# A change to a kernel

A Trainium2 kernel in raw Bass. Each change is traced through the code before it is run; then its result is given, and at the end why.

## The inputs

From the reference program:

~~~python
D_MODEL = 1024
BATCH = 1
SEQ = 256
DEPTH = 1
GRID_W = 64
CTX_LEN = 256
HEAD_DIM = 64
N_Q_HEADS = 8
N_KV_HEADS = 2
Q_GROUP = N_Q_HEADS // N_KV_HEADS
ATT_Q_W = N_Q_HEADS * HEAD_DIM
ATT_KV_W = N_KV_HEADS * HEAD_DIM
Q_BLOCK = 128
ROPE_THETA = 10000.0
ROPE_AXIS_DIM = HEAD_DIM // 2
HY_W = D_MODEL // 4
HY_ORDER = 2
HY_SHORT = 3
HY_BANDS = 16
HY_EMB = 2 * HY_BANDS + 1
HY_FFN = 64
HY_DECAY_TARGET = 1e-2
HY_DECAY_SHORT_PCT = 0.3
HY_DECAY_LONG_PCT = 1.5
FN_GROUPS = 4
FN_GROUP_W = D_MODEL // 16
FN_W = FN_GROUPS * FN_GROUP_W
MIX_W = ATT_Q_W + HY_W + FN_W
N_BRANCH = 3
OFF_Q = 0
OFF_K = OFF_Q + ATT_Q_W
OFF_V = OFF_K + ATT_KV_W
OFF_HY = OFF_V + ATT_KV_W
OFF_FN = OFF_HY + (HY_ORDER + 1) * HY_W
OFF_GATE = OFF_FN + FN_W
IN_W = OFF_GATE + N_BRANCH * D_MODEL
N_EXPERTS = 16
EXPERT_FF = 2 * D_MODEL
CAPACITY_FACTOR = 2
EPS = 1e-6
DEPTH_2 = 2
PLE_DIM = 256
D_MIX = D_MODEL
MLA_HEADS = 8
MLA_NOPE = 64
MLA_ROPE = 32
MLA_V = 64
Q_LORA = 256
KV_LORA = 128
def setup_inputs(seed=0):
    out = dict(first_inputs(seed))
    for name, value in second_inputs(seed + 1).items():
        if name != "x":
            out[name + "_2"] = value
    return out
def setup_inputs(seed=0):
    import zlib
    import numpy as np
    out = dict(_drawn_inputs(seed))
    spreads = {}
    factors = {'norm1_g': 5.089,
     'norm2_g': 5.782,
     'q_gain': 8.0,
     'k_gain': 8.0,
     'hy_short_b': 6.568,
     'hy_f_b1': 5.246,
     'hy_f_b2': 4.217,
     'hy_f_freq': 8.0,
     'q_norm_2': 7.341,
     'kv_norm_2': 3.752,
     'group_out_norm_2': 3.273}
    for name, (base, spread) in spreads.items():
        noise = np.random.default_rng([zlib.crc32(name.encode()), seed]).standard_normal(out[name].shape)
        drawn = base * np.exp(spread * noise) if base else spread * noise
        out[name] = jnp.asarray(drawn.astype(out[name].dtype))
    for name, factor in factors.items():
        out[name] = (out[name] * factor).astype(out[name].dtype)
    return out
~~~

## The kernel

This version passes the check below. Parts that the changes do not touch are left out, as marked.

~~~python
import math
from contextlib import ExitStack
import numpy as np
import concourse.bass as bass
from concourse import mybir
EPS = 1e-6
TAU = 2.0 * math.pi
C1 = 6.28125
C2 = float(np.float32(round((TAU - C1) * 2.0**21) / 2.0**21))
C3 = float(np.float32(TAU - C1 - C2))
MAGIC = 12582912.0
SLOTS = 6
class Queue:
    def __init__(self, engine, sem, chained):
        self.engine, self.sem, self.chained, self.n, self.seen = engine, sem, chained, 0, {}
    def wait(self, *marks):
        for mark in marks:
            if mark is not None and self.seen.get(mark[0].num, 0) < mark[1]:
                self.seen[mark[0].num] = mark[1]
                self.engine.wait_ge(mark[0], mark[1])
    def do(self, fn, *marks, mark=True):
        self.wait(*marks)
        if self.chained:
            self.wait((self.sem, self.n))
        instruction = fn(self.engine)
# ... lines 26 to 30 left out
def program(nc, D, out):
# ... lines 32 to 37 left out
    with ctx:
        scope = [ctx]
        def sb(name, shape, dt=f32):
            return scope[-1].enter_context(nc.sbuf_tensor(name, shape, dt))
# ... lines 42 to 44 left out
        dve = Queue(nc.vector, sem("s_dve"), True)
        act = Queue(nc.scalar, sem("s_act"), True)
        pool = Queue(nc.gpsimd, sem("s_pool"), True)
        s_out = sem("s_out")
        PS = ctx.enter_context(nc.psum_tensor("PS", [128, 8, 512], f32))
        ring = sb("ring", [128, SLOTS, 2048])
        XN = sb("XN", [128, 2, 1024])
        T1 = sb("T1", [128, 1024])
        T2 = sb("T2", [128, 1024])
        SS = sb("SS", [128, 2, 512])
# ... lines 55 to 61 stand in the diff
        l_masks = l_pT = l_late
        def const(name, t=None):
            d = D[name]
            if t is None:
                t = sb("c_" + name, list(d.shape), d.dtype)
            s = sem("l_" + name)
            nc.scalar.dma_start(t[tuple(slice(None) for _ in d.shape)], d).then_inc(s, 16)
            return t, (s, 16)
        ident, l_id = const("ident")
# ... lines 71 to 73 left out
        gT = sb("c_gT", [128, 86])
# ... lines 75 to 84 left out
        mix = sb("mix", [128, 8, 256])
        ctx_t, l_ctx = const("ctx_t", mix[:, :, :].rearrange("p (m a) b -> p m (a b)", m=2))
# ... lines 87 to 101 left out
        gT, l_gT = const("gT", gT)
# ... lines 103 to 105 left out
        class Item:
            def __init__(self, src, shape):
                self.n = len(items)
                self.src = src
                self.free = None
                slot = self.n % SLOTS
                size = int(np.prod(shape))
                flat = ring[:, slot, 0:size]
                self.dst = flat if len(shape) == 1 else flat.rearrange("p (a b) -> p a b", a=shape[0])
                self.ap = self.dst
                self.mark = (s_ring[slot], 16 * (self.n // SLOTS + 1))
                items.append(self)
        def item(name, i, shape=None):
            src = D[name][i]
            return Item(src, list(src.shape[1:]) if shape is None else shape)
        XT = sb("XT", [128, 8, 256])
        XT2 = sb("XT2", [128, 8, 256])
# ... lines 123 to 127 left out
        PT = sb("PT", [128, 2, 512])
        QT = sb("QT", [128, 8, 256])
        KT = XT2
        VV = sb("VV", [128, 4, 128])
        AT = sb("AT", [128, 2, 512])
        QK = AT[:, :, :].rearrange("p m (h d) -> p m h d", h=8)
        def V(fn, *w):
            return dve.do(fn, *w)
        def A(fn, *w):
            return act.do(fn, *w)
        def G(fn, *w):
            return pool.do(fn, *w)
        def mm(o, l, r, start, stop, *w, mark=False, skip=False):
            return pe.do(lambda e: e.matmul(o, l, r, start=start, stop=stop, skip_group_check=skip),
                         *w, mark=mark)
        def tr(o, i, *w, mark=False):
            n = i.shape[0]
            return pe.do(lambda e: e.transpose(o, i, ident[0:n, 0:n]), *w, mark=mark)
        free = [[] for _ in range(8)]
        def take(b):
            pe.wait(*free[b])
            free[b] = []
        def copy(q, o, i, *w):
            if q is act:
                return A(lambda e: e.activation(o, i, ACT.Copy), *w)
            return V(lambda e: e.tensor_copy(o, i), *w)
# ... lines 154 to 162 left out
        def rstd(col, n, width, after, scale=1.0):
            s = stat[:, col:col + n]
            v = stat[:, col + 32:col + 32 + n]
            t = stat[:, col + 64:col + 64 + n]
            G(lambda e: e.tensor_scalar(v, s, 1.0 / width, EPS, ALU.mult, ALU.add), after)
            p = G(lambda e: e.tensor_tensor(s, v, mhalf[:, 0:n], ALU.pow), g_half)
            V(lambda e: e.tensor_tensor(t, s, s, ALU.mult), p)
            V(lambda e: e.tensor_tensor(t, t, v, ALU.mult))
            V(lambda e: e.tensor_scalar(t, t, -0.5 * scale, 1.5 * scale, ALU.mult, ALU.add))
            return V(lambda e: e.tensor_tensor(s, s, t, ALU.mult))
        def normalise(src, *w, o=None):
            o = XN if o is None else o
            for m in range(2):
                a = A(lambda e, m=m: e.activation(T1[:, :], src[:, m, :], ACT.Square,
                                                  accum_out=stat[:, m:m + 1]), *w)
# ... lines 178 to 181 left out
        def turned(src, dst, n, banks, marks, sc=None, sh=None, extra=()):
            done = []
            for k0 in range(0, n, 2):
                b = banks[(k0 // 2) % len(banks)]
                take(b)
                ks = range(k0, min(k0 + 2, n))
                for k in ks:
                    for m in range(2):
                        t = tr(PS[:, b, (k % 2) * 256 + m * 128:(k % 2) * 256 + m * 128 + 128],
                               src[:, m, k * 128:k * 128 + 128], l_id, *marks, mark=(k == ks[-1] and m == 1))
                step()
                for k in ks:
                    o, i = dst[:, k, :], PS[:, b, (k % 2) * 256:(k % 2) * 256 + 256]
                    q = (dve, act)[(k0 // 2) % 2]
                    if sc is None:
                        d = copy(q, o, i, t, *extra)
                    else:
                        d = affine(q, o, i, sc(k), None if sh is None else sh(k), t, *extra)
                    free[b].append(d)
                done.append(d)
            return done[-2:]
# ... lines 203 to 206 left out
        queue = []
        side = []
        def step(n=1):
            for _ in range(n):
                if side and next(side[0], None) is None:
                    side.pop(0)
                while queue and next(queue[0], None) is None:
                    queue.pop(0)
# ... lines 215 to 217 left out
        def drain():
            while queue or side:
                step()
# ... lines 221 to 264 left out
        HR = HRI[:, 0, :, :]
        HI = HRI[:, 1, :, :]
# ... lines 267 to 337 left out
        for half, src, mk in ((0, XT, m_xT), (1, XT2, m_cT)):
# ... lines 339 to 344 left out
        it.free = kv_last
# ... lines 346 to 376 left out
        def hy_work(n):
# ... lines 378 to 380 left out
            for i in range(2):
                for k in range(8):
                    t = mm(PS[:, b, i * 256:i * 256 + 256], it.ap[:, k, i * 128:i * 128 + 128], XT[:, k, :],
                           k == 0, k == 7, it.mark, mark=(k == 7))
                    if k == 3 or (k == 7 and i == 0):
                        yield 1
            it.free = t
            yield 1
            d = copy(dve, HP[:, :, 1:257], PS[:, b, :].rearrange("p (a b) -> p a b", a=2), t, g0)
# ... lines 390 to 398 left out
            yield 1
            take(b)
            for i in range(2):
                for m in range(2):
                    t = tr(PS[:, b, m * 256 + i * 128:m * 256 + i * 128 + 128], HS[:, n % 2, i, m * 128:m * 128 + 128],
                           d, mark=(i == 1 and m == 1))
            t_u[n % 2] = t
            yield 1
            d = copy(act, U[:, :, n * 256:n * 256 + 256], PS[:, b, :].rearrange("p (m c) -> p m c", m=2), t)
# ... lines 408 to 410 left out
        def fn_work():
            it = item("wfn", 0)
            take(7)
            for m in range(2):
                for k in range(8):
                    t = mm(PS[:, 7, m * 256:m * 256 + 256], XT[:, k, m * 128:m * 128 + 128], it.ap[:, k, :],
                           k == 0, k == 7, it.mark, mark=(k == 7))
                    if k == 3 or (k == 7 and m == 0):
                        yield 1
            it.free = t
            yield 1
            d = copy(act, fx, PS[:, 7, :].rearrange("p (a b) -> p a b", a=2), t)
            free[7].append(d)
            d_fx.append(d)
        def head_norm(src, o, nh, hd, col, gain, scale, *w):
            for m in range(2):
                a = A(lambda e, m=m: e.activation(T1[:, 0:nh * hd].rearrange("p (h d) -> p h d", h=nh),
                                                  src(m), ACT.Square), *w)
                a = V(lambda e, m=m: e.tensor_reduce(stat[:, col + m * nh:col + m * nh + nh],
                                                     T1[:, 0:nh * hd].rearrange("p (h d) -> p h d", h=nh), X, ALU.add), a)
                act.wait(a)
                step()
            r = rstd(col, 2 * nh, hd, a, scale)
            for m in range(2):
                V(lambda e, m=m: e.tensor_tensor(
                    o(m), src(m), stat[:, col + m * nh:col + m * nh + nh].unsqueeze(2).to_broadcast([128, nh, hd]),
                    ALU.mult), *w)
                r = V(lambda e, m=m: e.tensor_tensor(
# ... lines 439 to 445 stand in the diff
            t = tmp[:, 0:nh * hd].rearrange("p (h d) -> p h d", h=nh)
            V(lambda e: e.tensor_tensor(first(t), second(o), first(s).to_broadcast([128, nh, hd // 2]), ALU.mult))
            V(lambda e: e.tensor_tensor(second(t), first(o), second(s).to_broadcast([128, nh, hd // 2]), ALU.mult))
            V(lambda e: e.tensor_tensor(o, o, c.to_broadcast([128, nh, hd]), ALU.mult))
            return V(lambda e: e.tensor_tensor(o, o, t, ALU.add))
        g0 = G(lambda e: e.memset(HP[:, :, 0:1], 0.0), *m_xT)
        g0 = G(lambda e: e.memset(HP[:, :, 257:258], 0.0))
        queue.append(hy_work(0))
        queue.append(hy_work(1))
        queue.append(hy_work(2))
        queue.append(fn_work())
        ev2 = XT2[:, 4:8, :].rearrange("p (i a) b -> p i (a b)", i=2)
        queue.append(after_side())
        for n in range(12):
            queue.append(gate_work(n))
            if n < 8:
                queue.append(mod_work(n + 4, ev2, {4: 0, 5: 0, 10: 1, 11: 1}.get(n + 4)))
        even = lambda a: a[:, :, 0::2]
        odd = lambda a: a[:, :, 1::2]
        kn = SS[:, 0, :].rearrange("p (t h d) -> p t h d", t=4, h=2)
        kv_ps = PS[:, 4:6, :].rearrange("p a (m c) -> p (a m) c", m=2)
        vv = VV[:, :, 0:128]
        d_v = V(lambda e: e.tensor_copy(vv, kv_ps[:, :, 128:256]), kv_last)
        k_ps = lambda t: kv_ps[:, t, 0:128].rearrange("p (h d) -> p h d", h=2)
        head_norm(lambda m: k_ps(m), lambda m: kn[:, m], 2, 64, 0, small[:, 64:128], 1.0, kv_last, d_v)
# ... lines 471 to 476 stand in the diff
        q_ps = lambda m: PS[:, m, :].rearrange("p (h d) -> p h d", h=8)
        d_q = head_norm(q_ps, lambda m: QK[:, m, :, 0:64], 8, 64, 0, small[:, 0:64], 0.125, q_last)
        free[0] += [d_q]
        free[1] += [d_q]
        for m in range(2):
            d_q = rope(QK[:, m, :, 0:64], m, 8, ropeA[:, m, 0, :], ropeA[:, m, 1, :], even, odd, T2)
        def heads_T(src, dst, nh, hd, mark_in, banks=(0, 1)):
            done = []
            for h2 in range(0, nh, 2):
                b = banks[(h2 // 2) % 2]
                take(b)
                for i in range(2):
                    for m in range(2):
                        t = tr(PS[0:hd, b, i * 256 + m * 128:i * 256 + m * 128 + 128], src(m, h2 + i),
                               l_id, mark_in, mark=(i == 1 and m == 1))
                step()
                d = copy((dve, act)[(h2 // 2) % 2], dst[0:hd, h2:h2 + 2, :].rearrange("p a b -> p (a b)"),
                         PS[0:hd, b, :], t)
                free[b].append(d)
                done.append(d)
            return done[-2:]
        marks = []
        kt1 = KT[0:64, 0:4, :].rearrange("p (g a) b -> p g (a b)", g=2)
        take(0)
        take(1)
        for g in range(2):
            for t4 in range(4):
                t = tr(PS[0:64, g, t4 * 128:t4 * 128 + 128], kn[:, t4, g, :], l_id, d_k, mark=(t4 == 3))
            d = copy((dve, act)[g], kt1[:, g, :], PS[0:64, g, :], t)
            free[g].append(d)
# ... lines 507 to 527 stand in the diff
                        SS[:, b, :].rearrange("p (h w) -> p h w", h=nh),
                        PS[:, b, :].rearrange("p (h w) -> p h w", h=nh),
                        mask.unsqueeze(1).to_broadcast([128, nh, w]), ALU.add), t,
                        st[g - 2].get("e") if g > 1 else None)
                    free[b].append(t)
                r = V(lambda e: e.tensor_reduce(nm[:, b, 0:nh], src.rearrange("p (h w) -> p h w", h=nh), X,
                                                ALU.max, negate=True), t, st[g - 2].get("e") if g > 1 else None)
# ... lines 535 to 541 stand in the diff
                    free[b].append(x)
            def turn(g):
                b = g % 2
                take(2 + b)
                for i in range(4):
                    t = tr(PS[:, 2 + b, i * 128:i * 128 + 128], PB[:, b, i * 128:i * 128 + 128], st[g]["e"],
                           mark=(i == 3))
                st[g]["t"] = t
                d = copy((dve, act)[b], PT[:, b, :], PS[:, 2 + b, :], t, st[g - 2].get("p") if g > 1 else None)
# ... lines 551 to 564 stand in the diff
                    step(steps)
                if 0 < g <= n:
                    turn(g - 1)
                    step(steps)
# ... lines 569 to 590 stand in the diff
                for k in range(2):
                    for m in range(2):
                        t = mm(PS[:, i, k * 256:k * 256 + 256], dft[:, i, m, k * 128:k * 128 + 128], z(m),
                               m == 0, m == 1, *w, mark=True)
            step(3)
            zs = [PS[:, i, :].rearrange("p (k c) -> p k c", k=2) for i in range(2)]
            hs = [h[:, :, order * 256:order * 256 + 256] for h in (HR, HI)]
            v3 = lambda a: a.rearrange("p (k c) -> p k c", k=2)
            ya, yb = v3(PT[:, 0, :]), v3(PT[:, 1, :])
            t1, t2 = v3(SS[:, 0, :]), v3(SS[:, 1, :])
            V(lambda e: e.tensor_tensor(ya, zs[0], hs[0], ALU.mult), t)
            V(lambda e: e.tensor_tensor(t1, zs[1], hs[1], ALU.mult))
            da = V(lambda e: e.tensor_tensor(ya, ya, t1, ALU.subtract))
            V(lambda e: e.tensor_tensor(yb, zs[0], hs[1], ALU.mult))
            V(lambda e: e.tensor_tensor(t2, zs[1], hs[0], ALU.mult))
# ... lines 606 to 609 left out
            for m in range(2):
                for i, y in enumerate((ya, yb)):
                    for k in range(2):
                        t = mm(PS[:, 2, m * 256:m * 256 + 256], dftT[:, i, k, m * 128:m * 128 + 128], y[:, k, :],
                               i == 0 and k == 0, i == 1 and k == 1, db, l_dftT, mark=True)
            step(2)
# ... lines 616 to 622 left out
        while not (d_filter and len(m_u) == 3 and d_fx):
            step()
        z2 = T1[:, 0:512].rearrange("p (m c) -> p m c", m=2)
        d = long_conv(lambda m: U[:, m, 0:256], lambda m: z2[:, m, :], lambda m: U[:, m, 256:512], 0, *m_u, d_filter[0])
        hyo = AT[:, :, 0:256]
        d = long_conv(lambda m: z2[:, m, :], lambda m: hyo[:, m, :], lambda m: U[:, m, 512:768], 1, d)
        hyT = QT[:, 4:6, :]
        m_hy = turned(hyo, hyT, 2, (0, 1), [d])
        d = d_fx[0]
        f1 = PT
        for c in range(2):
            b = 4 + c
            take(b)
            for m in range(2):
                t = mm(PS[:, b, :], fx[:, m, c * 128:c * 128 + 128], dft[:, 2 + m, :, :].rearrange("p a b -> p (a b)"),
                       m == 0, m == 1, d, mark=True)
            step()
            dd = copy((dve, act)[c], f1[:, c, :], PS[:, b, :], t)
# ... lines 641 to 649 left out
        drain()
        for n in range(4):
# ... lines 652 to 665 left out
            for j, (b, t) in enumerate(ms):
                d_g = A(lambda e: e.activation(g(j), g(j), ACT.Sigmoid), d_gate[4 * j + n])
                dst = o if j == 0 else T1[:, 0:512]
# ... lines 669 to 822 left out
        for m in range(2):
            src = PS[:, 4 + 2 * m:6 + 2 * m, :].rearrange("p a b -> p (a b)")
# ... lines 825 to 829 left out
        def norm_row(m, after, o):
            a = A(lambda e: e.activation(T1[:, :], XR[:, m, :], ACT.Square, accum_out=stat[:, m:m + 1]), after)
            r = rstd(m, 1, 1024, a)
            if m == 0:
                return V(lambda e: e.tensor_scalar(o[:, 0, :], XR[:, 0, :], stat[:, 0:1], None, ALU.mult))
            return A(lambda e: e.activation(o[:, 1, :], XR[:, 1, :], ACT.Copy, scale=stat[:, 1:2]), r)
        row = item("rows", 0)
        nx = []
        for m in range(2):
            x = norm_row(m, d_last[m], XR)
            x = V(lambda e, m=m: e.tensor_tensor(XR[:, m, :], XR[:, m, :], row.ap, ALU.mult), row.mark, x)
            nx.append(norm_row(m, x, XN))
        row.free = x
        XH = sb("XH", [128, 8, 256], f32r)
        XL = sb("XL", [128, 8, 256], f32r)
        NW = 3
        WH = sb("WH", [128, NW, 2048], f32r)
        WL = sb("WL", [128, NW, 2048], f32r)
        w_free = [d_last[1]] * NW
        w_n = 0
        def split(name, i):
# ... lines 851 to 854 left out
            size = int(np.prod(it.src.shape[1:]))
            h, lo, flat = WH[:, n, 0:size], WL[:, n, 0:size], ring[:, it.n % SLOTS, 0:size]
            a = A(lambda e: e.activation(h, flat, ACT.Copy), it.mark, w_free[n])
            d = V(lambda e: e.tensor_tensor(lo, flat, h.bitcast(f32), ALU.subtract), a, it.mark)
            it.free = d
            v = lambda t: t.rearrange("p (a b) -> p a b", a=it.src.shape[1])
            return v(h), v(lo), d, n
        plan = []
        for l in range(2):
            for lf in (2 * l, 2 * l + 1):
# ... lines 865 to 867 left out
                if lf == 2 * l:
                    plan += [("wia", 2 * l + i) for i in range(2)] + [("wid", 6 * l + i) for i in range(6)]
                    plan += [("wo2", 4 * l + i) for i in range(4)]
            plan += [("wpg", 4 * l + i) for i in range(4)]
        ready = []
        fetched = 0
        def fetch(name, i):
            nonlocal fetched
            assert plan[fetched] == (name, i)
            while len(ready) < min(fetched + NW, len(plan)):
                ready.append(split(*plan[len(ready)]))
            fetched += 1
            return ready[fetched - 1]
        def mm3(o, l, r, start, stop, *w, mark=False):
# ... lines 882 to 899 stand in the diff
                for k in (k0, k0 + 1):
                    i = PS[:, b, (k % 2) * 256:(k % 2) * 256 + 256]
                    d = V(lambda e: e.scalar_tensor_tensor(XL[:, k, :], i, sc(k), XH[:, k, :].bitcast(f32),
                                                           ALU.mult, ALU.subtract), a)
                free[b].append(d)
                done.append((a, d))
            return done
        pf = sb("pf", [128, 2])
        V(lambda e: e.tensor_copy(pf[:, :], posi[:, :]), l_pos)
        ang = T1[:, 0:96].rearrange("p (m c) -> p m c", m=2)
        for m in range(2):
            V(lambda e, m=m: e.tensor_scalar(ang[:, m, :], invs[:, :], pf[:, m:m + 1], None, ALU.mult), l_inv)
        d = sine(T1, T2, 128, 96)
        sn = sb("sn", [128, 2, 48])
        cs = sb("cs", [128, 2, 48])
        a = A(lambda e: e.activation(sn[:, :, :], ang, ACT.Sin), d)
        a = A(lambda e: e.activation(cs[:, :, :], ang, ACT.Sin, scale=0.5))
        V(lambda e: e.tensor_tensor(cs[:, :, :], cs[:, :, :], cs[:, :, :], ALU.mult), a)
        V(lambda e: e.tensor_scalar(cs[:, :, :], cs[:, :, :], -2.0, 1.0, ALU.mult, ALU.add))
        RM = sb("RM", [128, 2, 2, 32])
        RD = sb("RD", [128, 2, 2, 64])
        for tab, n, o in ((RM, 16, 0), (RD, 32, 16)):
# ... lines 922 to 925 left out
        halves = [(lambda a: a[:, :, 0:16], lambda a: a[:, :, 16:32]), (lambda a: a[:, :, 0:32], lambda a: a[:, :, 32:64])]
        def add_normed(src, gain_row, scale, ts, banks=(), last=False):
            row = item("rows", gain_row)
            xs, nx = [], []
            for m in range(2):
                a = A(lambda e: e.activation(T1[:, :], src(m), ACT.Square, accum_out=stat[:, m:m + 1]), ts[m])
                rstd(m, 1, 1024, a, scale)
                V(lambda e: e.scalar_tensor_tensor(T2[:, :], src(m), stat[:, m:m + 1], row.ap,
                                                   ALU.mult, ALU.mult), row.mark)
                xs.append(V(lambda e: e.tensor_tensor(XR[:, m, :], XR[:, m, :], T2[:, :], ALU.add)))
                for b in banks[2 * m:2 * m + 2]:
                    free[b].append(xs[m])
                if not last:
                    nx.append(norm_row(m, xs[m], XN))
            row.free = xs[1]
            return xs if last else nx
        def acc(m):
            return PS[:, 4 + 2 * m:6 + 2 * m, :].rearrange("p a b -> p (a b)")
        def ffn(lf, gcol, gain_row):
            mk = turned3(XN, nx, lambda k: gT[:, gcol + k:gcol + k + 1])
# ... lines 946 to 953 left out
            def up(n):
                for j, name in enumerate(("fg", "fu")):
                    wh, wl, w, slot_ = fetch(name, lf * 11 + n)
                    b = 2 * (n % 2) + j
                    take(b)
                    for i in range(2):
                        c = slice(i * 128, i * 128 + 128)
                        for k in range(8):
                            t = mm3(PS[:, b, i * 256:i * 256 + 256], (wh[:, k, c], wl[:, k, c]),
                                    (XH[:, k, :], XL[:, k, :]), k == 0, k == 7, w, *mk[k // 2], mark=(k == 7))
                    w_free[slot_] = t
                    if j == 0:
                        a = A(lambda e: e.activation(SS[:, n % 2, :], PS[:, b, :], ACT.Silu), t, hm.get(n - 2))
# ... lines 967 to 969 left out
                a = A(lambda e: e.activation(HH_[:, n % 3, :], HF[:, n % 2, :], ACT.Copy), d, dn.get(n - 3))
                hm[n] = V(lambda e: e.tensor_tensor(HL_[:, n % 3, :], HF[:, n % 2, :],
                                                    HH_[:, n % 3, :].bitcast(f32), ALU.subtract), a)
            def down(n):
                wh, wl, w, slot_ = fetch("fd", lf * 11 + n)
                ts = []
                for m in range(2):
                    for i in range(2):
                        c1 = slice(i * 256 + m * 128, i * 256 + m * 128 + 128)
                        for c in range(2):
                            c2 = slice(c * 512, c * 512 + 512)
                            t = mm3(PS[:, 4 + 2 * m + c, :], (HH_[:, n % 3, c1], HL_[:, n % 3, c1]),
                                    (wh[:, i, c2], wl[:, i, c2]), n == 0 and i == 0, n == 10 and i == 1,
                                    w, hm[n], mark=(i == 1 and c == 1))
                    ts.append(t)
                w_free[slot_] = dn[n] = t
                return ts
# ... lines 987 to 993 left out
        def wide_rows(name, l, rd):
            for b in (4, 5, 6, 7):
                take(b)
            for j in range(4):
                c, kh = j // 2, j % 2
                wh, wl, w, slot_ = fetch(name, 4 * l + j)
                ts = []
                for m in range(2):
                    for k in range(4):
                        kk = 4 * kh + k
                        t = mm3(PS[:, 4 + 2 * m + c, :], tuple(x[:, kk, m * 128:m * 128 + 128] for x in (XH, XL)),
                                (wh[:, k, :], wl[:, k, :]), kk == 0, kk == 7, w, *rd[kk // 2], mark=(k == 3))
                    ts.append(t)
                w_free[slot_] = t
            return ts
        def token_rows(names, width, bank, rd):
            for b in range(2):
# ... lines 1011 to 1074 stand in the diff
                    b = 2 * m + c
                    take(b)
                    for k in range(2):
                        t = mm(PS[:, b, 0:384], LT[:, k, m * 128:m * 128 + 128], it.ap[:, k, c * 384:c * 384 + 384],
                               k == 0, k == 1, it.mark, *m_lt, mark=(k == 1))
                    d_mq = V(lambda e, m=m, c=c, b=b: e.tensor_scalar(
# ... lines 1081 to 1131 stand in the diff
            mk = turned3(XN, nx, lambda k: gT[:, g0_ + 24 + k:g0_ + 25 + k])
            it = item("wple", l)
            for m in range(2):
                for c in range(2):
                    take(2 * m + c)
                    for k in range(2):
                        t_p = mm(PS[:, 2 * m + c, :], pT[:, l, k, m * 128:m * 128 + 128],
                                 it.ap[:, k, c * 512:c * 512 + 512], k == 0, k == 1, it.mark, l_pT, mark=(k == 1))
            it.free = t_p
            t = wide_rows("wpg", l, mk)
            ts = []
            for m in range(2):
                a = A(lambda e, m=m: e.activation(XN[:, m, :], acc(m), ACT.Sigmoid), t[m])
                pb_ = PS[:, 2 * m:2 * m + 2, :].rearrange("p a b -> p (a b)")
                ts.append(V(lambda e, m=m, pb_=pb_: e.tensor_tensor(XN[:, m, :], pb_, XN[:, m, :], ALU.mult), a, t_p))
                for b in range(2):
                    free[4 + 2 * m + b].append(a)
                    free[2 * m + b].append(ts[m])
            nx = add_normed(lambda m: XN[:, m, :], 4 + 4 * l, 1.0, ts, last=(l == 1))
        sync = Queue(nc.sync, None, False)
        for it in items:
            if it is first_expert_item:
                nc.sync.dma_start(masks, D["masks"]).then_inc(l_late[0], 16)
                nc.sync.dma_start(pT, D["pT"]).then_inc(l_late[0], 16)
            if it.n >= SLOTS:
                sync.wait(items[it.n - SLOTS].free)
            nc.sync.dma_start(it.dst, it.src).then_inc(it.mark[0], 16)
        for m in range(2):
            sync.wait(nx[m])
            nc.sync.dma_start(out[0, m * 128:m * 128 + 128, :], XR[:, m, :]).then_inc(s_out, 16)
        sync.wait((s_out, 32))
def constants():
# ... lines 1164 to 1173 left out
    row = np.repeat(np.arange(n // 64), 64).astype(np.float64)
# ... lines 1175 to 1218 left out
    mk = np.stack([np.where(causal, 0.0, -1e30), np.where(cnt > 0, np.log(np.maximum(cnt, 1)), -1e30)])
# ... lines 1220 to 1238 left out
    row = lambda a: np.ascontiguousarray(np.broadcast_to(a[:, None, :], (a.shape[0], 128, a.shape[1])))
# ... lines 1240 to 1288 left out
def kernel(**inputs):
# ... lines 1290 to 1294 left out
    D = {k: nc.dram_tensor(f"in_{k}", a.shape, _mybir.dt.from_np(a.dtype), kind="ExternalInput").ap()
# ... lines 1296 to 1300 left out
~~~

## The check

Each version is built for the chip and then run in the instruction-level simulator with its race detector on. The run must end, and the outputs must be finite and agree with the reference within bounds. A version can fail by a data race, a semaphore race, a deadlock, NaN or inf, wrong values, a read of memory that it has not written, or a refusal by the build. The simulator fills memory that was never written with NaN and refuses most reads of bytes that still belong to an earlier tile.

## Change 1, to the kernel above

~~~diff
--- before.py
+++ after.py
@@ -55,7 +55,7 @@
         stat = sb("stat", [128, 96])
         mhalf = sb("mhalf", [128, 32])
         nm = sb("nm", [128, 2, 8])
-        den = sb("den", [128, 2, 8])
+        den = sb("den", [128, 2, 2, 8])
         masks = sb("masks", [128, 2, 2, 256])[:, :, :, :]
         pT = sb("pT", [128, 2, 2, 256])[:, :, :, :]
         l_late = (sem("l_late"), 32)
@@ -439,7 +439,6 @@
                     o(m), o(m), gain.unsqueeze(1).to_broadcast([128, nh, hd]), ALU.mult), l_small)
             return r
         def rope(o, m, nh, cos2, sin2, first, second, tmp):
-            step()
             c = cos2.unsqueeze(1)
             s = sin2.unsqueeze(1)
             hd = cos2.shape[-1]
@@ -471,6 +470,7 @@
         d_k = head_norm(lambda m: k_ps(2 + m), lambda m: kn[:, 2 + m], 2, 64, 0, small[:, 64:128], 1.0, kv_last)
         dve.wait(l_ropeA)
         for m in range(2):
+            step()
             d_k = rope(kn[:, m], m, 2, ropeA[:, m, 0, :], ropeA[:, m, 1, :], even, odd, T2)
         free[4] += [d_k]
         free[5] += [d_k]
@@ -507,21 +507,28 @@
             marks.append(d)
         m_kt = marks
         m_qt = heads_T(lambda m, h: QK[:, m, h, 0:64], QT, 8, 64, d_q, (2, 3))
-        def attend(groups, q_of, k_of, v_of, mask_of, ready, steps=1):
-            take(4)
-            take(5)
+        class Heads:
+            def __init__(self, q, k, v, mask, ready, o, den, finish):
+                self.q, self.k, self.v, self.mask, self.ready = q, k, v, mask, ready
+                self.o, self.den, self.finish = o, den, finish
+        def attend(groups, steps=1):
             n = len(groups)
             st = [dict() for _ in range(n)]
             def scores(g):
-                hs, m, w = groups[g]
+                hs, m, w, at = groups[g]
                 b = g % 2
                 take(b)
+                if g and groups[g - 1][3] is not at:
+                    drain()
+                if g == 0 or groups[g - 1][3] is not at:
+                    take(at.o)
+                    take(at.o + 1)
                 for i, h in enumerate(hs):
-                    t = mm(PS[:, b, i * w:i * w + w], q_of(h, m), k_of(h, w), True, True,
-                           *ready, mark=(i == len(hs) - 1))
+                    t = mm(PS[:, b, i * w:i * w + w], at.q(h, m), at.k(h, w), True, True,
+                           *at.ready, mark=(i == len(hs) - 1))
                 src = PS[:, b, :]
                 nh = len(hs)
-                mask = mask_of(m, w)
+                mask = at.mask(m, w)
                 if mask is not None:
                     src = SS[:, b, :]
                     t = V(lambda e: e.tensor_tensor(
@@ -535,7 +542,7 @@
                 for i, h in enumerate(hs):
                     x = A(lambda e, i=i, h=h: e.activation(PB[:, b, i * w:i * w + w], src[:, i * w:i * w + w],
                                                            ACT.Exp, bias=nm[:, b, i:i + 1],
-                                                           accum_out=den[:, m, h:h + 1]),
+                                                           accum_out=at.den[:, m, h:h + 1]),
                           r, st[g - 2].get("t") if g > 1 else None)
                 st[g]["e"] = x
                 if mask is None:
@@ -551,14 +558,23 @@
                 free[2 + b].append(d)
                 st[g]["c"] = d
             def values(g):
-                hs, m, w = groups[g]
+                hs, m, w, at = groups[g]
                 b = g % 2
                 for i, h in enumerate(hs):
                     for kt in range(w // 128):
-                        t = mm(PS[:, 4 + m, h * 64:h * 64 + 64],
-                               PT[:, b, i * w + kt * 128:i * w + kt * 128 + 128], v_of(h, kt),
+                        t = mm(PS[:, at.o + m, h * 64:h * 64 + 64],
+                               PT[:, b, i * w + kt * 128:i * w + kt * 128 + 128], at.v(h, kt),
                                kt == 0, kt == w // 128 - 1, st[g]["c"], mark=True)
                 st[g]["p"] = t
+                if g == n - 1 or groups[g + 1][3] is not at:
+                    V(lambda e: e.reciprocal(at.den, at.den), st[g]["e"])
+                    for m in range(2):
+                        d = V(lambda e, m=m: e.tensor_tensor(
+                            AT[:, m, :].rearrange("p (h d) -> p h d", h=8),
+                            PS[:, at.o + m, :].rearrange("p (h d) -> p h d", h=8),
+                            at.den[:, m, :].unsqueeze(2).to_broadcast([128, 8, 64]), ALU.mult), t)
+                        free[at.o + m].append(d)
+                        at.finish(m, d)
             for g in range(n + 2):
                 if g < n:
                     scores(g)
@@ -569,22 +585,14 @@
                 if g > 1:
                     values(g - 2)
                     step(steps)
-            last = st[n - 1]["p"]
-            V(lambda e: e.reciprocal(den[:, :, :], den[:, :, :]), st[n - 1]["e"])
-            for m in range(2):
-                d = V(lambda e, m=m: e.tensor_tensor(
-                    AT[:, m, :].rearrange("p (h d) -> p h d", h=8),
-                    PS[:, 4 + m, :].rearrange("p (h d) -> p h d", h=8),
-                    den[:, m, :].unsqueeze(2).to_broadcast([128, 8, 64]), ALU.mult), last)
-                free[4 + m].append(d)
-            return d
-        d = attend([([h], m, 512) for h in range(8) for m in range(2)],
-                   lambda h, m: QT[0:64, h, m * 128:m * 128 + 128],
-                   lambda h, w: kt1[:, h // 4, :],
-                   lambda h, kt: VV[:, kt, (h // 4) * 64:(h // 4) * 64 + 64],
-                   lambda m, w: None, m_kt + m_qt + [d_v])
+        d_at = []
+        heads = Heads(lambda h, m: QT[0:64, h, m * 128:m * 128 + 128],
+                      lambda h, w: kt1[:, h // 4, :],
+                      lambda h, kt: VV[:, kt, (h // 4) * 64:(h // 4) * 64 + 64],
+                      lambda m, w: None, m_kt + m_qt + [d_v], 4, den[:, 0], lambda m, d: d_at.append(d))
+        attend([([h], m, 512, heads) for h in range(8) for m in range(2)])
         attT = QT[:, 0:4, :]
-        m_att = turned(AT, attT, 4, (0, 1), [d])
+        m_att = turned(AT, attT, 4, (0, 1), d_at)
         def long_conv(z, o, gate, order, *w):
             for i in range(2):
                 take(i)
@@ -882,18 +890,19 @@
             mm(o, l[0], r[0], start, False, *w, skip=True)
             mm(o, l[0], r[1], False, False, skip=True)
             return mm(o, l[1], r[0], False, stop, mark=mark, skip=True)
-        def turned3(src, after, sc):
+        def turned3(src, after, sc, pairs=(0, 1, 2, 3)):
             done = []
-            ts = []
-            for b in range(4):
+            ts = {}
+            for b in pairs:
                 take(b)
             for m in range(2):
-                for k in range(8):
-                    ts.append(tr(PS[:, k // 2, (k % 2) * 256 + m * 128:(k % 2) * 256 + m * 128 + 128],
-                                 src[:, m, k * 128:k * 128 + 128], l_id, after[m], mark=(k % 2 == 1)))
-            for k0 in range(0, 8, 2):
-                b = k0 // 2
-                t = ts[9 + k0]
+                for b in pairs:
+                    for k in (2 * b, 2 * b + 1):
+                        ts[b] = tr(PS[:, b, (k % 2) * 256 + m * 128:(k % 2) * 256 + m * 128 + 128],
+                                   src[:, m, k * 128:k * 128 + 128], l_id, after[m], mark=(k % 2 == 1))
+            for b in pairs:
+                k0 = 2 * b
+                t = ts[b]
                 for k in (k0, k0 + 1):
                     i = PS[:, b, (k % 2) * 256:(k % 2) * 256 + 256]
                     a = affine(act, XH[:, k, :], i, sc(k), None, t, l_gT)
@@ -1011,64 +1020,95 @@
                 take(bank + b)
             for j, nm_ in enumerate(names):
                 wh, wl, w, slot_ = fetch(*nm_)
+                ts = []
                 for m in range(2):
                     for k in range(4):
                         kk = 4 * j + k
                         t = mm3(PS[:, bank + m, 0:width], tuple(x[:, kk, m * 128:m * 128 + 128] for x in (XH, XL)),
                                 (wh[:, k, :], wl[:, k, :]), kk == 0, kk == 7, w, *rd[kk // 2], mark=(k == 3))
+                    ts.append(t)
                 w_free[slot_] = t
-            return t
+            return ts
         for l in range(2):
             g0_ = l * 40
             nx = ffn(2 * l, g0_, 1 + 4 * l)
             inner = ExitStack()
             scope.append(inner)
-            XT2 = sb(f"XT2_{l}", [128, 8, 256])
-            KT = XT2
+            LT = KT = sb(f"KT_{l}", [128, 8, 256])
             QT = sb(f"QT_{l}", [128, 8, 256])
-            mix = sb(f"mix_{l}", [128, 8, 256])
+            DQK = sb(f"DQK_{l}", [128, 2, 2, 8, 64])
+            DT = sb(f"DT_{l}", [128, 2, 4, 256])
             VV = sb(f"VV_{l}", [128, 4, 512])
-            AT = sb(f"AT_{l}", [128, 2, 512])
             PP = sb(f"PP_{l}", [128, 4, 512])
             PB, PT = PP[:, 0:2, :], PP[:, 2:4, :]
             QK = sb(f"QK_{l}", [128, 2, 8, 96])
+            AT = QK[:, :, :, :].rearrange("p m h d -> p (m h d)")[:, 0:1024].rearrange("p (m d) -> p m d", m=2)
             mk = turned3(XN, nx, lambda k: gT[:, g0_ + 8 + k:g0_ + 9 + k])
             t_a = token_rows([("wia", 2 * l), ("wia", 2 * l + 1)], 416, 0, mk)
+            m_dil = []
+            def dil_work():
+                for i in range(3):
+                    take(6)
+                    take(7)
+                    for j in range(2):
+                        wh, wl, w, slot_ = fetch("wid", (3 * l + i) * 2 + j)
+                        ts = []
+                        for m in range(2):
+                            for k in range(4):
+                                kk = 4 * j + k
+                                t = mm3(PS[:, 6 + m, :], tuple(x[:, kk, m * 128:m * 128 + 128] for x in (XH, XL)),
+                                        (wh[:, k, :], wl[:, k, :]), kk == 0, kk == 7, w, *mk[kk // 2], mark=(k == 3))
+                            ts.append(t)
+                            if m == 1:
+                                w_free[slot_] = t
+                            yield 1
+                    if i == 2:
+                        for m in range(2):
+                            m_dil.append(copy(act, VV[:, m, :], PS[:, 6 + m, :], ts[m]))
+                            free[6 + m].append(m_dil[-1])
+                        return
+                    dst = DQK[:, i]
+                    d_r = []
+                    for m in range(2):
+                        s = 0.125 if i == 0 else 1.0
+                        d = V(lambda e: e.tensor_scalar(dst[:, m], PS[:, 6 + m, :].rearrange("p (h d) -> p h d", h=8),
+                                                        s, None, ALU.mult), ts[m])
+                        free[6 + m].append(d)
+                        yield 1
+                        d_r.append(rope(dst[:, m], m, 8, RD[:, m, 0, :], RD[:, m, 1, :], *halves[1], T2))
+                        yield 1
+                    for b in range(2):
+                        take(6 + b)
+                        for c in range(2):
+                            for m in range(2):
+                                h = 4 * b + 2 * c
+                                t = tr(PS[:, 6 + b, c * 256 + m * 128:c * 256 + m * 128 + 128],
+                                       dst[:, m, h:h + 2, :].rearrange("p h d -> p (h d)"), d_r[m],
+                                       mark=(c == 1 and m == 1))
+                        yield 1
+                        d = copy((dve, act)[b], DT[:, i, 2 * b:2 * b + 2, :].rearrange("p a b -> p (a b)"),
+                                 PS[:, 6 + b, :], t)
+                        free[6 + b].append(d)
+                        m_dil.append(d)
+            queue.append(dil_work())
+            step(2)
             lat = XN[:, :, 0:416]
-            for m in range(2):
-                a = A(lambda e, m=m: e.activation(T1[:, 0:256], PS[:, m, 0:256], ACT.Square,
-                                                  accum_out=stat[:, m:m + 1]), t_a)
-            r = rstd(0, 2, 256, a)
-            for m in range(2):
-                a2 = A(lambda e, m=m: e.activation(T1[:, 0:128], PS[:, m, 256:384], ACT.Square,
-                                                   accum_out=stat[:, 8 + m:9 + m]))
-            r = rstd(8, 2, 128, a2)
-            for m in range(2):
-                V(lambda e, m=m: e.tensor_scalar(lat[:, m, 0:256], PS[:, m, 0:256], stat[:, m:m + 1], None, ALU.mult))
-                V(lambda e, m=m: e.tensor_scalar(lat[:, m, 256:384], PS[:, m, 256:384], stat[:, 8 + m:9 + m], None,
-                                                 ALU.mult))
-                d = V(lambda e, m=m: e.tensor_copy(lat[:, m, 384:416], PS[:, m, 384:416]))
+            d_kr = []
+            for m in range(2):
+                A(lambda e: e.activation(T1[:, 0:256], PS[:, m, 0:256], ACT.Square, scale=0.5**0.5,
+                                         accum_out=stat[:, 2 * m:2 * m + 1]), t_a[m])
+                a = A(lambda e: e.activation(T1[:, 0:128], PS[:, m, 256:384], ACT.Square,
+                                             accum_out=stat[:, 2 * m + 1:2 * m + 2]))
+                rstd(2 * m, 2, 128, a)
+                V(lambda e: e.tensor_scalar(lat[:, m, 0:256], PS[:, m, 0:256], stat[:, 2 * m:2 * m + 1], None, ALU.mult))
+                V(lambda e: e.tensor_scalar(lat[:, m, 256:384], PS[:, m, 256:384], stat[:, 2 * m + 1:2 * m + 2], None,
+                                            ALU.mult))
+                d = V(lambda e: e.tensor_copy(lat[:, m, 384:416], PS[:, m, 384:416]))
+                free[m].append(d)
+                step()
                 kr = lat[:, m, 384:416].unsqueeze(1)
-                d_kr = rope(kr, m, 1, RM[:, m, 0, :], RM[:, m, 1, :], *halves[0], T2)
-                free[m].append(d)
-            LT = XT2
-            m_lt = turned(lat, LT, 3, (2, 3), [d_kr], lambda k: gT[:, 80 + 3 * l + k:81 + 3 * l + k], None)
-            t_d = [token_rows([("wid", (3 * l + i) * 2), ("wid", (3 * l + i) * 2 + 1)], 512, 4 if i == 0 else 6, mk)
-                   for i in range(2)]
-            DQ = mix[:, 0:4, :].rearrange("p a b -> p (a b)").rearrange("p (m h d) -> p m h d", m=2, h=8)
-            DK = mix[:, 4:8, :].rearrange("p a b -> p (a b)").rearrange("p (m h d) -> p m h d", m=2, h=8)
-            for i, dst in enumerate((DQ, DK)):
-                for m in range(2):
-                    b = (4, 6)[i] + m
-                    s = 0.125 if i == 0 else 1.0
-                    d = V(lambda e, m=m, b=b, s=s, dst=dst: e.tensor_scalar(
-                        dst[:, m], PS[:, b, :].rearrange("p (h d) -> p h d", h=8), s, None, ALU.mult), t_d[i])
-                    free[b].append(d)
-                    d_dqk = rope(dst[:, m], m, 8, RD[:, m, 0, :], RD[:, m, 1, :], *halves[1], T2)
-            t = token_rows([("wid", (3 * l + 2) * 2), ("wid", (3 * l + 2) * 2 + 1)], 512, 4, mk)
-            for m in range(2):
-                d_dv = copy(act, VV[:, m, :], PS[:, 4 + m, :], t)
-                free[4 + m].append(d_dv)
+                d_kr.append(rope(kr, m, 1, RM[:, m, 0, :], RM[:, m, 1, :], *halves[0], T2))
+            m_lt = turned(lat, LT, 3, (2, 3), d_kr, lambda k: gT[:, 80 + 3 * l + k:81 + 3 * l + k], None)
             it = item("wqu", l)
             for m in range(2):
                 for c in range(2):
@@ -1081,51 +1121,58 @@
                         QK[:, m, 4 * c:4 * c + 4, :], PS[:, b, 0:384].rearrange("p (h d) -> p h d", h=4),
                         96.0 ** -0.5, None, ALU.mult), t)
                     free[b].append(d_mq)
+                step()
             it.free = t
-            for m in range(2):
-                d_mq = rope(QK[:, m, :, 64:96], m, 8, RM[:, m, 0, :], RM[:, m, 1, :], *halves[0], T2)
-            m_qt = heads_T(lambda m, h: QK[:, m, h, :], QT, 8, 96, d_mq, (0, 1))
             it = item("wkvu", l)
             KK = PP[:, :, :].rearrange("p a b -> p (a b)")[:, 0:1536].rearrange("p (m h d) -> p m h d", m=2, h=8)
+            d_mk = []
             for m in range(2):
                 for c in range(2):
-                    b = 4 + 2 * m + c
+                    b = 4 + c
+                    q = (dve, act)[c]
                     take(b)
                     t = mm(PS[:, b, :], LT[:, 2, m * 128:m * 128 + 128], it.ap[:, c * 512:c * 512 + 512],
                            True, True, it.mark, *m_lt, mark=True)
                     src = PS[:, b, :].rearrange("p (h d) -> p h d", h=4)
-                    copy(dve, KK[:, m, 4 * c:4 * c + 4, 0:64], src[:, :, 0:64], t)
-                    d_vm = copy(dve, VV[:, 2 + m, c * 256:c * 256 + 256].rearrange("p (h d) -> p h d", h=4),
-                                src[:, :, 64:128])
-                    free[b].append(d_vm)
-                d_kk = V(lambda e, m=m: e.tensor_copy(KK[:, m, :, 64:96],
-                                                      lat[:, m, 384:416].unsqueeze(1).to_broadcast([128, 8, 32])))
+                    copy(q, KK[:, m, 4 * c:4 * c + 4, 0:64], src[:, :, 0:64], t)
+                    d = copy(q, VV[:, 2 + m, c * 256:c * 256 + 256].rearrange("p (h d) -> p h d", h=4),
+                             src[:, :, 64:128])
+                    d_mk.append(d)
+                    free[b].append(d)
+                step()
+                d_mk.append(V(lambda e: e.tensor_copy(KK[:, m, :, 64:96],
+                                                      lat[:, m, 384:416].unsqueeze(1).to_broadcast([128, 8, 32]))))
             it.free = t
-            m_kt = heads_T(lambda m, h: KK[:, m, h, :], KT, 8, 96, d_kk, (2, 3))
-            groups = [([0, 1, 2, 3], 0, 128), ([4, 5, 6, 7], 0, 128)] + [([h, h + 1], 1, 256) for h in (0, 2, 4, 6)]
-            def group_norm(which, after):
-                for m in range(2):
-                    a = A(lambda e, m=m: e.activation(T1[:, 0:512], AT[:, m, :], ACT.Square,
-                                                      accum_out=stat[:, m:m + 1]), after)
-                r = rstd(0, 2, 512, a)
-                for m in range(2):
-                    d = V(lambda e, m=m: e.tensor_scalar(XN[:, m, which * 512:which * 512 + 512], AT[:, m, :],
-                                                         stat[:, m:m + 1], None, ALU.mult))
-                return d
-            d = attend(groups, lambda h, m: QT[0:96, h, m * 128:m * 128 + 128],
-                       lambda h, w: KT[0:96, h, 0:w],
-                       lambda h, kt: VV[:, 2 + kt, h * 64:h * 64 + 64],
-                       lambda m, w: masks[:, 0, m, 0:w], m_qt + m_kt + [d_vm, l_masks])
-            group_norm(0, d)
-            m_qt = heads_T(lambda m, h: DQ[:, m, h, :], QT, 8, 64, d_dqk, (0, 1))
-            m_kt = heads_T(lambda m, h: DK[:, m, h, :], KT, 8, 64, d_dqk, (2, 3))
-            d = attend(groups, lambda h, m: QT[0:64, h, m * 128:m * 128 + 128],
-                       lambda h, w: KT[0:64, h, 0:w],
-                       lambda h, kt: VV[:, kt, h * 64:h * 64 + 64],
-                       lambda m, w: masks[:, 1, m, 0:w], m_qt + m_kt + [d_dv, l_masks])
-            d = group_norm(1, d)
+            for m in range(2):
+                d_mq = rope(QK[:, m, :, 64:96], m, 8, RM[:, m, 0, :], RM[:, m, 1, :], *halves[0], T2)
+                step()
+            pe.wait(*d_mk)
+            m_kt = heads_T(lambda m, h: KK[:, m, h, :], KT, 8, 96, None, (2, 3))
+            m_qt = heads_T(lambda m, h: QK[:, m, h, :], QT, 8, 96, d_mq, (0, 1))
+            nx = []
+            def group_norm(which):
+                def finish(m, after):
+                    a = A(lambda e: e.activation(T1[:, 0:512], AT[:, m, :], ACT.Square,
+                                                 accum_out=stat[:, m:m + 1]), after)
+                    rstd(m, 1, 512, a)
+                    nx.append(V(lambda e: e.tensor_scalar(XN[:, m, which * 512:which * 512 + 512], AT[:, m, :],
+                                                          stat[:, m:m + 1], None, ALU.mult)))
+                return finish
+            mla = Heads(lambda h, m: QT[0:96, h, m * 128:m * 128 + 128],
+                        lambda h, w: KT[0:96, h, 0:w],
+                        lambda h, kt: VV[:, 2 + kt, h * 64:h * 64 + 64],
+                        lambda m, w: masks[:, 0, m, 0:w], m_qt + m_kt + d_mk + [l_masks], 4, den[:, 0],
+                        group_norm(0))
+            half = lambda h: slice(64 * (h % 2), 64 * (h % 2) + 64)
+            dil = Heads(lambda h, m: DT[half(h), 0, h // 2, m * 128:m * 128 + 128],
+                        lambda h, w: DT[half(h), 1, h // 2, 0:w],
+                        lambda h, kt: VV[:, kt, h * 64:h * 64 + 64],
+                        lambda m, w: masks[:, 1, m, 0:w], m_dil, 6, den[:, 1], group_norm(1))
+            attend([(hs, m, 512 // len(hs), at) for at in (mla, dil)
+                    for hs, m in [([0, 1, 2, 3], 0), ([4, 5, 6, 7], 0)] + [([h, h + 1], 1) for h in (0, 2, 4, 6)]])
+            sc = lambda k: gT[:, g0_ + 32 + k:g0_ + 33 + k]
+            mk = turned3(XN, nx[0:2], sc, (0, 1)) + turned3(XN, nx[2:4], sc, (2, 3))
             scope.pop().close()
-            mk = turned3(XN, [d, d], lambda k: gT[:, g0_ + 32 + k:g0_ + 33 + k])
             t = wide_rows("wo2", l, mk)
             nx = add_normed(acc, 2 + 4 * l, 1.0, t, (4, 5, 6, 7))
             nx = ffn(2 * l + 1, g0_ + 16, 3 + 4 * l)
~~~

### Trace

1. Hunks in order.
 - `den` becomes [128,2,2,8].
 - `step()` leaves `rope`, and the k rope loop gains one.
 - `attend` takes `Heads` records, and banks `at.o + m` hold the values.
 - Finalisation moves into `values`, and `d_at` replaces `d`.
 - `turned3` gains `pairs`, and `token_rows` returns a list.
 - Layer 2 gets `DQK`, `DT`, `LT = KT`, and `AT` laid over `QK`.
 - The generator `dil_work` takes banks 6 and 7.
 - Latent norms run per `m`, `wkvu` moves to banks 4 and 5, and `group_norm` runs per `m`.
 - One `attend` covers both head sets, followed by two `turned3` calls.

2. Can a generator re-enter itself? `dil_work` calls `rope`, `tr`, `copy` and `fetch`. `rope` no longer holds `step()`, and none of the others shows one. `heads_T` and `turned` do step, but `dil_work` calls neither. T2 is written and read only inside `rope` on the chained Vector queue, and no yield falls inside it.

3. Late names: `dil_work` reads `mk` and `l` when stepped. `mk` is next assigned after `attend`, and `drain()` in `scores(6)` has emptied the queue by then. `m_dil` is handed over by reference and is unpacked at `*at.ready` after that drain. It then holds four transposed copies and two value copies.

4. Fetch order: the plan is wia two, wid 6l..6l+5, wo2 four. `(3 * l + i) * 2 + j` gives 6l..6l+5. Fetch number f splits f+2, whose weight slot is that of fetch f-1. `w_free[slot_]` for f-1 is set at m==1 before the yield, and no main-line fetch comes before the drain. Ring items `wqu` and `wkvu` receive `free` after at most a few splits, so a load six items later does not wait on something that itself needs that load.

5. Banks while `dil_work` is alive: token_rows uses 0,1, `turned` 2,3, `wqu` 0..3, `wkvu` 4,5, `heads_T` 0..3, and MLA attention 0..5. `dil_work` alone uses 6,7. At g=6 the order is `take(b)`, `drain()`, `take(6)`, `take(7)`. The value copies put their marks in `free[6]` and `free[7]`, so those matmuls wait.

6. Latents, m=0: squares fill stat 0 and 1 after `t_a[0]`. The scale sqrt(0.5) halves a 256-wide sum, and `rstd(..., 128)` then divides by 256 in all. Column 1 is a 128-wide sum over 128. m=1 uses columns 2,3, with scratch at 34,35 and 66,67, so nothing overlaps. `free[m]` gets a Vector mark that follows the ScalarE read through `rstd`. XN is overwritten only behind `t_a[m]`, which follows the XN transposes; the Trainium skill (TensorE) says matmuls complete in program order.

7. KV: for each m, bank 4 is drained by Vector and bank 5 by ScalarE, both after `t`. Each queue's second copy is chained behind its first, and its mark is in `d_mk`. The rope part appended to `d_mk` completes KK. `pe.wait(*d_mk)` precedes the transposes, and `Queue.wait` skips the `None`. KT overwrites LT only after transposes that follow every LT matmul.

8. DT layout: h = 4b+2c and the chunk is 2b+c = h//2. A [128 tokens, 128] transpose puts the even head on partitions 0-63 and the odd head on 64-127, matching `half(h)`. Both matmul operands start on the same partition, 0 or 64.

9. The changeover. Groups 0..5 are MLA, 6..11 dilated. `values(5)` runs in trip 7, after `scores(6)` and `scores(7)` wrote `den[:, 1]`. The reciprocal touches `den[:, 0]`, complete at `st[5]["e"]`. Last trip: `values(11)` finalises through `g == n - 1`. A single shared `den` would have been corrupted here; the extra dimension keeps them apart.

10. AT over QK: AT covers the first 1024 of 1536 floats. Does anything still read QK? Its last readers are the `heads_T` transposes, before the scores on TensorE, and the AT write waits on the last value matmul. The dilated AT writes come after the MLA squares, since the Vector queue waited on Pool, which waited on the square.

11. Masks: `dil` omits `l_masks`, but MLA's TensorE wait for it already precedes the Vector mask reads through `t`.

12. `turned3`: pairs (0,1) need XN columns 0:512 and get nx[0:2]; pairs (2,3) get nx[2:4]. Joined, `mk` has four entries for `mk[kk // 2]`. XH is overwritten after transposes that follow every `dil_work` matmul.

13. Space. Inner tensors: six of 8192 plus QK 6144 = 55296 bytes, against 51200 before. Visible persistent tensors: ring 49152, XN 8192, T1, T2, SS 12288, masks and pT 8192, XH and XL 16384, WH and WL 49152, XR 8192 if shaped like XN, and roughly 4 KiB of small ones. That is near 206 of 208 KiB. Left-out allocations keep the total from being closed; the visible part fits.

14. Row tiles: in `scores`, the dilated group [0,1,2,3] issues four matmuls into one bank, alternating rows 0-63 and 64-127, with no wait between them. The PSUM page of the Trainium skill says writes from different row tiles to one bank and quadrant can collide, and that software must order them. Columns are disjoint (i*128), so no bytes overlap. On silicon this is a real hazard. Whether the simulator's detector models collisions inside one engine is not shown; the results themselves come out right under ordered execution.

15. First attention: `take(4)` and `take(5)` now follow `take(0)` with no step between. `d_at` carries both marks, and the remaining queued work still drains.

16. Weighing: data flow, slots, banks and marks close everywhere traced. The riskiest new access is the alternating row halves of `DT` sharing a score bank. It is closed for values by disjoint columns and in-order completion, but open as a bank conflict if the detector looks inside TensorE. Space is second. The forecast is a pass, with a PSUM bank conflict as the leading alternative.

Verdict before the run: it passes the check (chance of passing: 66 in 100).

### Result

The version failed with a data race.

~~~text
PsumBankConflict: PSUM bank conflict (core 0): PE WRITE(PS) and the earlier PE WRITE(PS) both use PSUM bank 0, partitions 0-31, and nothing orders them: the earlier instruction is PE instruction #4225 and engine PE is only synchronized with PE instructions through #4210. PSUM collision: two Tensor Engine matmuls from different row tiles (stationary operands at SBUF partitions 0 and 64, tiling mode 64x128) write the same PSUM bank quadrant (partitions 0-127 and 0-127) without ordering. The PE array runs different row tiles of one tiling mode concurrently; on trn2 this is NRT error 1004 (PSUM_COLLISION) at 4 or more fp32 columns per matmul and silently wrong sums at 1-2 columns.
Prior Instruction I-7523 :  PE Matmult wait:S[s_dve]>=544 out=[dt.float32@PS_set:[[4096, 128], [1, 128]]] in=[dt.float32@DT_0_set+1024:[[2048, 64], [1, 128]], dt.float32@DT_0_set:[[2048, 64], [1, 128]]] start_tensor_calc=True stop_tensor_calc=True tile_size=(64, 128) tile_position=(0, 0) 
Current Instruction I-7524 :  PE Matmult out=[dt.float32@PS_set+128:[[4096, 128], [1, 128]]] in=[dt.float32@DT_0_set+132096:[[2048, 64], [1, 128]], dt.float32@DT_0_set+131072:[[2048, 64], [1, 128]]] start_tensor_calc=True stop_tensor_calc=True tile_size=(64, 128) tile_position=(64, 0) 
~~~

## Trying a fix

Step 14 found it: #4225 (I-7523) and I-7524 are the dilated scores for m=0, heads 0 and 1. `half(h)` gives stationary partitions 0 and 64; both outputs, at offsets 0 and 128, lie in bank 0. The two-head groups repeat this; each bank needs heads of one parity.

~~~diff
--- before.py
+++ after.py
@@ -1170,5 +1170,5 @@
                         lambda m, w: masks[:, 1, m, 0:w], m_dil, 6, den[:, 1], group_norm(1))
             attend([(hs, m, 512 // len(hs), at) for at in (mla, dil)
-                    for hs, m in [([0, 1, 2, 3], 0), ([4, 5, 6, 7], 0)] + [([h, h + 1], 1) for h in (0, 2, 4, 6)]])
+                    for hs, m in [([0, 2, 4, 6], 0), ([1, 3, 5, 7], 0)] + [([h, h + 2], 1) for h in (0, 1, 4, 5)]])
             sc = lambda k: gT[:, g0_ + 32 + k:g0_ + 33 + k]
             mk = turned3(XN, nx[0:2], sc, (0, 1)) + turned3(XN, nx[2:4], sc, (2, 3))
~~~

Groups 6 to 11 now alternate even and odd heads, so bank 0 sees only row tile 0 and bank 1 only row tile 64. Every head still occurs once per `m`; `q`, `k`, `v` and `den` use its number, and the score columns use its place in the group. Group count, widths, marks and space stay unchanged. MLA accepts the same order. The remaining risk is a later fault in the dilated finish or second layer, which the stopped run may have hidden. Chance of passing: 88 in 100.

The patched version passed the check.

The run confirms that grouping heads by parity cures the fault and that the later groups and second layer pass; the patched version was not run on a chip. "Each bank needs heads of one parity" is too strong: a wait between matmuls of different halves would also do. Nothing of the change is given up, though the MLA groups, which had no fault, are reordered too. The printed lines show no other place to mend.

## Why change 1 failed

The Trainium skill's PSUM page decides the case: different row tiles may not access one bank at the same time, and software must order them. It measured error 1004 at four or more fp32 columns; here there are 128, so a chip can be expected to raise it. Before the change, `heads_T` put every head at partition 0, so the same loop stayed on one row tile and queue order was enough.

The trace in hindsight. Step 14 called the conflict "a real hazard", then discounted it with "the results themselves come out right under ordered execution". It left open whether the detector looks inside one engine, and step 16 still forecast a pass. The PSUM page gives two overlapping TensorE writes from different row tiles of one tiling mode into one bank and quadrant as a `PSUM_COLLISION`, which the hardware does not arbitrate, and the check reports the unordered pair as a data race.

Step 16 repeats the slip with "closed for values by disjoint columns and in-order completion". Completion order does not prevent simultaneous access: the TensorE page shows matmuls on different row groups starting about 4 ns apart. Disjoint columns still share the bank and its quadrants.

Step 8 had the decisive fact, starts at 0 or 64, but compared only the two operands of one matmul. Step 2's "T2 is written and read only inside `rope`" is too wide: `add_normed` also writes and reads it, on the Vector queue, but not while `dil_work` is alive, so no fault follows. Step 13's sums recount correctly, and both versions were built, so the space doubt was no fault. The patched version keeps the layout of `DT` and changes only which heads share a group.

To carry over. When a change puts matmul operands at different start partitions, list the row tile of each matmul into the same PSUM bank and quadrant. If the row tile changes within one tiling mode and nothing makes the later matmul wait for the earlier one, count it as a bank conflict even when the output columns are disjoint.
